# Rescheduling the sample DeltaNet step among the last two gate projection units, the hand-over into the branch projections, and the first residual load

A Trainium2 kernel in raw Bass, reviewed for correctness before it was run.

## The reference

~~~python
import math
import jax, jax.numpy as jnp
from jax import lax
import numpy as np
D_MODEL = 1024
BATCH = 1
SEQ = 1024
DEPTH = 1
DEC_BATCH = 8
DEC_SEQ = 1
PAST_LEN = 1024
PAGE_SIZE = 128
DIL_GROUPS = ((128, 1), (512, 4), (2048, 16))
N_GROUPS = len(DIL_GROUPS)
HEADS_PER_GROUP = 4
ATT_HEADS = N_GROUPS * HEADS_PER_GROUP
ATT_HEAD_DIM = 64
ATT_WIDTH = ATT_HEADS * ATT_HEAD_DIM
ATT_OUT_WIDTH = HEADS_PER_GROUP * ATT_HEAD_DIM
ALIBI_EXP = 8.0
DN_HEADS = 4
DN_HEAD_DIM = 128
DN_WIDTH = DN_HEADS * DN_HEAD_DIM
DN_CONV = 4
DN_CHUNK = 64
DT_MIN = 1e-3
DT_MAX = 1e-1
D_FF = 2816
FFN_CONV = 3
DEEPNORM_ALPHA = (2 * DEPTH) ** 0.25
DEEPNORM_BETA = (8 * DEPTH) ** -0.25
LN_EPS = 1e-5
RMS_EPS = 1e-6
OFF_DN_QKV = 3 * ATT_WIDTH
OFF_DN_Z = OFF_DN_QKV + 3 * DN_WIDTH
OFF_DN_BETA = OFF_DN_Z + DN_WIDTH
OFF_DN_A = OFF_DN_BETA + DN_HEADS
OFF_GATE = OFF_DN_A + DN_HEADS
IN_WIDTH = OFF_GATE + 2 * D_MODEL
kernel_name = 'hybrid_dilated_attn_gated_deltanet_convffn_deepnorm_step'
def _layer_norm(x, g, b):
    xf = x.astype(jnp.float32)
    mu = jnp.mean(xf, axis=-1, keepdims=True)
    var = jnp.mean(jnp.square(xf - mu), axis=-1, keepdims=True)
    return ((xf - mu) * lax.rsqrt(var + LN_EPS) * g.astype(jnp.float32) + b.astype(jnp.float32)).astype(x.dtype)
def _l2norm(x):
    return x * lax.rsqrt(jnp.sum(jnp.square(x), axis=-1, keepdims=True) + RMS_EPS)
def _causal_dwconv(x, w, prev):
    width, t = w.shape[0], x.shape[1]
    xp = jnp.concatenate([prev.astype(x.dtype), x], axis=1)
    out = w[0] * xp[:, :t]
    for j in range(1, width):
        out = out + w[j] * xp[:, j:j + t]
    return out, xp[:, t:]
def _alibi_slopes():
    h = jnp.arange(1, ATT_HEADS + 1, dtype=jnp.float32)
    return jnp.exp2(-ALIBI_EXP * h / ATT_HEADS).reshape(N_GROUPS, HEADS_PER_GROUP)
def _dilated_prompt(q, k, v, window, dilation, slopes):
    b, t, h, e = q.shape
    steps = window // dilation
    n_sub = t // dilation
    n_blk = -(-n_sub // steps)
    pad = n_blk * steps - n_sub
    def to_blocks(a):
        a = a.reshape(b, n_sub, dilation, h, e).transpose(0, 2, 1, 3, 4)
        a = jnp.pad(a, ((0, 0), (0, 0), (0, pad), (0, 0), (0, 0)))
        return a.reshape(b, dilation, n_blk, steps, h, e)
    def with_prev(a):
        prev = jnp.pad(a[:, :, :-1], ((0, 0), (0, 0), (1, 0), (0, 0), (0, 0), (0, 0)))
        return jnp.concatenate([prev, a], axis=3)
    qb = to_blocks(q)
    kb = with_prev(to_blocks(k))
    vb = with_prev(to_blocks(v))
    s = jnp.einsum('brnqhe,brnkhe->brnhqk', qb, kb, preferred_element_type=jnp.float32) * (e ** -0.5)
    qi = jnp.arange(steps)[:, None]
    kj = jnp.arange(2 * steps)[None, :]
    dist = steps + qi - kj
    blk = jnp.arange(n_blk)[:, None, None]
    valid = (dist >= 0) & (dist <= steps) & ((blk > 0) | (kj >= steps))
    bias = -slopes[:, None, None] * (dilation * dist).astype(jnp.float32)
    s = jnp.where(valid[:, None], s + bias, -jnp.inf)
    m = jnp.max(s, axis=-1, keepdims=True)
    p = jnp.exp(s - m)
    l = jnp.sum(p, axis=-1, keepdims=True)
    o = jnp.einsum('brnhqk,brnkhe->brnqhe', (p / l).astype(v.dtype), vb, preferred_element_type=jnp.float32)
    lse = (m + jnp.log(l))[..., 0].transpose(0, 1, 2, 4, 3)
    def from_blocks(a):
        a = a.reshape(b, dilation, n_blk * steps, *a.shape[4:])[:, :, :n_sub]
        return jnp.swapaxes(a, 1, 2).reshape(b, t, *a.shape[3:])
    return from_blocks(o), from_blocks(lse)
def _dilated_step(q, k_ext, v_ext, n_past, window, dilation, slopes):
    b, s_new, h, e = q.shape
    steps = window // dilation
    back = jnp.arange(steps + 1)
    idx = n_past + jnp.arange(s_new)[:, None] - dilation * back[None, :]
    valid = idx >= 0
    idx = jnp.maximum(idx, 0)
    kg = jnp.take(k_ext, idx, axis=1)
    vg = jnp.take(v_ext, idx, axis=1)
    sc = jnp.einsum('bshe,bsihe->bshi', q, kg, preferred_element_type=jnp.float32) * (e ** -0.5)
    bias = -slopes[:, None] * (dilation * back).astype(jnp.float32)
    sc = jnp.where(valid[:, None, :], sc + bias, -jnp.inf)
    m = jnp.max(sc, axis=-1, keepdims=True)
    p = jnp.exp(sc - m)
    l = jnp.sum(p, axis=-1, keepdims=True)
    o = jnp.einsum('bshi,bsihe->bshe', (p / l).astype(v_ext.dtype), vg, preferred_element_type=jnp.float32)
    return o, (m + jnp.log(l))[..., 0]
def _combine_groups(outs, lses):
    w = jax.nn.softmax(jnp.stack(lses, axis=0), axis=0)
    return jnp.sum(w[..., None] * jnp.stack(outs, axis=0), axis=0)
def _delta_chunked(q, k, v, beta, g):
    b, t, h, dk = q.shape
    dv = v.shape[-1]
    c = DN_CHUNK
    nc = t // c
    def chunks(a):
        return a.reshape(b, nc, c, h, a.shape[-1]).transpose(1, 0, 3, 2, 4)
    qc, kc, vc = chunks(q), chunks(k), chunks(v)
    bc = chunks(beta[..., None])
    gcum = jnp.cumsum(chunks(g[..., None])[..., 0], axis=-1)
    tri = jnp.tril(jnp.ones((c, c), dtype=bool))
    tri_strict = jnp.tril(jnp.ones((c, c), dtype=bool), -1)
    decay = jnp.exp(jnp.where(tri, gcum[..., :, None] - gcum[..., None, :], -jnp.inf))
    kk = jnp.einsum('nbhid,nbhjd->nbhij', kc * bc, kc)
    lower = jnp.where(tri_strict, kk * decay, 0.0) + jnp.eye(c, dtype=jnp.float32)
    rhs = jnp.concatenate([vc * bc, kc * bc * jnp.exp(gcum)[..., None]], axis=-1)
    sol = lax.linalg.triangular_solve(lower, rhs, left_side=True, lower=True, unit_diagonal=True)
    u0, wk = sol[..., :dv], sol[..., dv:]
    attn = jnp.einsum('nbhid,nbhjd->nbhij', qc, kc) * decay
    q_dec = qc * jnp.exp(gcum)[..., None]
    k_dec = kc * jnp.exp(gcum[..., -1:] - gcum)[..., None]
    g_last = jnp.exp(gcum[..., -1])
    def step(s, xs):
        u0_, wk_, attn_, qd_, kd_, gl_ = xs
        u = u0_ - jnp.einsum('bhid,bhde->bhie', wk_, s)
        o = jnp.einsum('bhid,bhde->bhie', qd_, s) + jnp.einsum('bhij,bhje->bhie', attn_, u)
        s = s * gl_[..., None, None] + jnp.einsum('bhid,bhie->bhde', kd_, u)
        return s, o
    s0 = jnp.zeros((b, h, dk, dv), jnp.float32)
    s_fin, o = lax.scan(step, s0, (u0, wk, attn, q_dec, k_dec, g_last))
    return o.transpose(1, 0, 3, 2, 4).reshape(b, t, h, dv), s_fin
def _delta_recurrent(q, k, v, beta, g, s0):
    def step(s, xs):
        q_, k_, v_, b_, g_ = xs
        s = s * jnp.exp(g_)[..., None, None]
        u = b_[..., None] * (v_ - jnp.einsum('bhd,bhde->bhe', k_, s))
        s = s + jnp.einsum('bhd,bhe->bhde', k_, u)
        return s, jnp.einsum('bhd,bhde->bhe', q_, s)
    xs = (jnp.swapaxes(q, 0, 1), jnp.swapaxes(k, 0, 1), jnp.swapaxes(v, 0, 1),
          jnp.swapaxes(beta, 0, 1), jnp.swapaxes(g, 0, 1))
    s_fin, o = lax.scan(step, s0, xs)
    return jnp.swapaxes(o, 0, 1), s_fin
def _deltanet(qkv_pre, z, b_raw, a_raw, conv_prev, s_prev, w_conv, a_log, dt_bias, w_norm):
    bsz, t = qkv_pre.shape[:2]
    qkv, conv_new = _causal_dwconv(qkv_pre, w_conv, conv_prev)
    qkv = jax.nn.silu(qkv.astype(jnp.float32)).reshape(bsz, t, 3, DN_HEADS, DN_HEAD_DIM)
    q = _l2norm(qkv[:, :, 0]) * (DN_HEAD_DIM ** -0.5)
    k = _l2norm(qkv[:, :, 1])
    v = qkv[:, :, 2]
    beta = jax.nn.sigmoid(b_raw.astype(jnp.float32))
    g = -jnp.exp(a_log.astype(jnp.float32)) * jax.nn.softplus(a_raw.astype(jnp.float32) + dt_bias.astype(jnp.float32))
    if s_prev is None:
        o, s_new = _delta_chunked(q, k, v, beta, g)
    else:
        o, s_new = _delta_recurrent(q, k, v, beta, g, s_prev.astype(jnp.float32))
    zf = z.astype(jnp.float32).reshape(bsz, t, DN_HEADS, DN_HEAD_DIM)
    o = o * lax.rsqrt(jnp.mean(jnp.square(o), axis=-1, keepdims=True) + RMS_EPS) * w_norm.astype(jnp.float32) * jax.nn.silu(zf)
    return o.reshape(bsz, t, DN_WIDTH).astype(qkv_pre.dtype), conv_new, s_new.astype(qkv_pre.dtype)
def _conv_ffn(h, prev, w_up, w_conv, b_conv, w_down):
    up = h @ w_up
    a, gate = up[..., :D_FF], up[..., D_FF:]
    a_c, buf_new = _causal_dwconv(a, w_conv, prev)
    return (jax.nn.gelu(a_c + b_conv) * gate) @ w_down, buf_new
def _layer(x, kv_prev, dn_conv_prev, dn_s_prev, ffn_prev, lp):
    b, t, _ = x.shape
    prompt = kv_prev is None
    if prompt:
        dn_conv_prev = jnp.zeros((b, DN_CONV - 1, 3 * DN_WIDTH), x.dtype)
        ffn_prev = jnp.zeros((b, FFN_CONV - 1, D_FF), x.dtype)
    proj = x @ lp['w_in']
    qkv_a = proj[..., :OFF_DN_QKV].reshape(b, t, 3, N_GROUPS, HEADS_PER_GROUP, ATT_HEAD_DIM)
    slopes = _alibi_slopes()
    outs, lses, kv_new = [], [], []
    for gi, (window, dil) in enumerate(DIL_GROUPS):
        q, k, v = qkv_a[:, :, 0, gi], qkv_a[:, :, 1, gi], qkv_a[:, :, 2, gi]
        kv = jnp.stack([k, v], axis=2)
        if prompt:
            o, lse = _dilated_prompt(q, k, v, window, dil, slopes[gi])
            keep = min(window, t)
            kv_new.append(kv[:, t - keep:])
        else:
            n_past = kv_prev[gi].shape[1]
            kv_ext = jnp.concatenate([kv_prev[gi].astype(x.dtype), kv], axis=1)
            o, lse = _dilated_step(q, kv_ext[:, :, 0], kv_ext[:, :, 1], n_past, window, dil, slopes[gi])
            kv_new.append(kv_ext[:, -n_past:])
        outs.append(o)
        lses.append(lse)
    o_att = _combine_groups(outs, lses).reshape(b, t, ATT_OUT_WIDTH).astype(x.dtype)
    o_dn, dn_conv_new, dn_s_new = _deltanet(
        proj[..., OFF_DN_QKV:OFF_DN_Z], proj[..., OFF_DN_Z:OFF_DN_BETA],
        proj[..., OFF_DN_BETA:OFF_DN_A], proj[..., OFF_DN_A:OFF_GATE],
        dn_conv_prev, dn_s_prev, lp['w_dn_conv'], lp['dn_a_log'], lp['dn_dt_bias'], lp['dn_onorm_w'])
    gate = jax.nn.sigmoid(proj[..., OFF_GATE:].astype(jnp.float32))
    merged = gate[..., :D_MODEL] * (o_att @ lp['w_att_out']) + gate[..., D_MODEL:] * (o_dn @ lp['w_dn_out'])
    mix = merged.astype(x.dtype) @ lp['w_o']
    h = _layer_norm(DEEPNORM_ALPHA * x + mix, lp['ln1_g'], lp['ln1_b'])
    f, ffn_new = _conv_ffn(h, ffn_prev, lp['w_up'], lp['w_ffn_conv'], lp['b_ffn_conv'], lp['w_down'])
    y = _layer_norm(DEEPNORM_ALPHA * h + f, lp['ln2_g'], lp['ln2_b'])
    return y, (kv_new[0], kv_new[1], kv_new[2], dn_conv_new, dn_s_new, ffn_new)
def setup_inputs(seed: int = 0) -> dict:
    key = jax.random.key(seed)
    ks = jax.random.split(key, 24)
    f32 = jnp.float32
    def nrm(k, shape, scale):
        return jax.random.normal(k, shape, f32) * scale
    lw = [min(w, PAST_LEN) for w, _ in DIL_GROUPS]
    def kv_shape(n):
        return (DEPTH, DEC_BATCH, n, 2, HEADS_PER_GROUP, ATT_HEAD_DIM)
    dt = jnp.exp(jax.random.uniform(ks[11], (DEPTH, DN_HEADS), f32, math.log(DT_MIN), math.log(DT_MAX)))
    return {
        'x_prompt': nrm(ks[0], (BATCH, SEQ, D_MODEL), 1.0),
        'x_sample': nrm(ks[1], (DEC_BATCH, DEC_SEQ, D_MODEL), 1.0),
        'cache_kv_w128': nrm(ks[2], kv_shape(lw[0]), 1.0),
        'cache_kv_w512': nrm(ks[3], kv_shape(lw[1]), 1.0),
        'cache_kv_w2048': nrm(ks[4], kv_shape(lw[2]), 1.0),
        'state_dn_conv': nrm(ks[5], (DEPTH, DEC_BATCH, DN_CONV - 1, 3 * DN_WIDTH), 1.0),
        'state_dn_S': nrm(ks[6], (DEPTH, DEC_BATCH, DN_HEADS, DN_HEAD_DIM, DN_HEAD_DIM), 0.3),
        'state_ffn_conv': nrm(ks[7], (DEPTH, DEC_BATCH, FFN_CONV - 1, D_FF), 1.0),
        'w_in': nrm(ks[8], (DEPTH, D_MODEL, IN_WIDTH), D_MODEL ** -0.5),
        'w_dn_conv': nrm(ks[9], (DEPTH, DN_CONV, 3 * DN_WIDTH), DN_CONV ** -0.5),
        'dn_a_log': jnp.log(jax.random.uniform(ks[10], (DEPTH, DN_HEADS), f32, 1.0, 16.0)),
        'dn_dt_bias': dt + jnp.log(-jnp.expm1(-dt)),
        'dn_onorm_w': 1.0 + nrm(ks[12], (DEPTH, DN_HEAD_DIM), 0.02),
        'w_att_out': nrm(ks[13], (DEPTH, ATT_OUT_WIDTH, D_MODEL), ATT_OUT_WIDTH ** -0.5 * DEEPNORM_BETA),
        'w_dn_out': nrm(ks[14], (DEPTH, DN_WIDTH, D_MODEL), DN_WIDTH ** -0.5 * DEEPNORM_BETA),
        'w_o': nrm(ks[15], (DEPTH, D_MODEL, D_MODEL), D_MODEL ** -0.5 * DEEPNORM_BETA),
        'ln1_g': 1.0 + nrm(ks[16], (DEPTH, D_MODEL), 0.02),
        'ln1_b': nrm(ks[17], (DEPTH, D_MODEL), 0.02),
        'w_up': nrm(ks[18], (DEPTH, D_MODEL, 2 * D_FF), D_MODEL ** -0.5),
        'w_ffn_conv': nrm(ks[19], (DEPTH, FFN_CONV, D_FF), FFN_CONV ** -0.5),
        'b_ffn_conv': nrm(ks[20], (DEPTH, D_FF), 0.02),
        'w_down': nrm(ks[21], (DEPTH, D_FF, D_MODEL), D_FF ** -0.5 * DEEPNORM_BETA),
        'ln2_g': 1.0 + nrm(ks[22], (DEPTH, D_MODEL), 0.02),
        'ln2_b': nrm(ks[23], (DEPTH, D_MODEL), 0.02),
    }
def reference(x_prompt, x_sample, cache_kv_w128, cache_kv_w512, cache_kv_w2048, state_dn_conv,
              state_dn_S, state_ffn_conv, w_in, w_dn_conv, dn_a_log, dn_dt_bias, dn_onorm_w,
              w_att_out, w_dn_out, w_o, ln1_g, ln1_b, w_up, w_ffn_conv, b_ffn_conv, w_down,
              ln2_g, ln2_b):
    def layer_params(l):
        return {'w_in': w_in[l], 'w_dn_conv': w_dn_conv[l], 'dn_a_log': dn_a_log[l],
                'dn_dt_bias': dn_dt_bias[l], 'dn_onorm_w': dn_onorm_w[l], 'w_att_out': w_att_out[l],
                'w_dn_out': w_dn_out[l], 'w_o': w_o[l], 'ln1_g': ln1_g[l], 'ln1_b': ln1_b[l],
                'w_up': w_up[l], 'w_ffn_conv': w_ffn_conv[l], 'b_ffn_conv': b_ffn_conv[l],
                'w_down': w_down[l], 'ln2_g': ln2_g[l], 'ln2_b': ln2_b[l]}
    yp, ys = x_prompt, x_sample
    p_states, s_states = [], []
    for l in range(DEPTH):
        lp = layer_params(l)
        yp, st_p = _layer(yp, None, None, None, None, lp)
        p_states.append(st_p)
        ys, st_s = _layer(ys, (cache_kv_w128[l], cache_kv_w512[l], cache_kv_w2048[l]),
                          state_dn_conv[l], state_dn_S[l], state_ffn_conv[l], lp)
        s_states.append(st_s)
    def stacked(states, i):
        return jnp.stack([st[i] for st in states], axis=0)
    return (yp, ys,
            stacked(p_states, 0), stacked(p_states, 1), stacked(p_states, 2),
            stacked(p_states, 3), stacked(p_states, 4), stacked(p_states, 5),
            stacked(s_states, 0), stacked(s_states, 1), stacked(s_states, 2),
            stacked(s_states, 3), stacked(s_states, 4), stacked(s_states, 5))
_drawn_inputs = setup_inputs
def setup_inputs(seed=0):
    import zlib
    import numpy as np
    out = dict(_drawn_inputs(seed))
    spreads = {}
    factors = {'dn_onorm_w': 94.533,
     'ln1_g': 2.725,
     'ln1_b': 2.711,
     'b_ffn_conv': 8.0,
     'ln2_g': 22.248,
     'ln2_b': 22.95,
     'w_att_out': 3.276}
    for name, (base, spread) in spreads.items():
        noise = np.random.default_rng([zlib.crc32(name.encode()), seed]).standard_normal(out[name].shape)
        drawn = base * np.exp(spread * noise) if base else spread * noise
        out[name] = __import__('jax').numpy.asarray(drawn.astype(out[name].dtype))
    for name, factor in factors.items():
        out[name] = (out[name] * factor).astype(out[name].dtype)
    return out
~~~

## The kernel before

This version passed the check below.

Parts that the change does not touch are left out, as marked.

~~~python
import numpy as np
import concourse.bass as bass
from concourse import mybir
from collections import namedtuple
from contextlib import ExitStack
F32 = mybir.dt.float32
F32R = mybir.dt.float32r
ALU = mybir.AluOpType
ACT = mybir.ActivationFunctionType
AX = mybir.AxisListType
P = 128
D_MODEL, SEQ, SAMPLES = 1024, 1024, 8
D_FF = 2816
DIL = ((128, 1), (512, 4), (2048, 16))
GROUPS, HPG, HD = 3, 4, 64
ATT_W = GROUPS * HPG * HD
DN_H, DN_D = 4, 128
TOK = SEQ + SAMPLES
THIRDS = 3
TW = TOK // THIRDS
KT = D_MODEL // P
FT = D_FF // P
OFF_DN = 3 * ATT_W
OFF_Z = OFF_DN + 3 * DN_H * DN_D
OFF_BA = OFF_Z + DN_H * DN_D
OFF_GATE = OFF_BA + 2 * DN_H
ALPHA = 2.0 ** 0.25
LN_EPS, RMS_EPS = 1e-5, 1e-6
NEG = -1e30
N_CONSTS = 3
CONV_PARTS = ((0, 2 * TW, 2), (2 * TW, SEQ, 3))
CONV_STEPS = 4 * len(CONV_PARTS)
SAMPLE_STEPS = 7
FFN_STEPS = 12
QUAD_STEPS = 6
SMALL_0, SMALL_S = 5, 19
BLOCKS = 8
TILES = SEQ // P
PAST = (128, 512, 1024)
SKEYS = (8, 8, 4)
SK = sum(SKEYS)
X_PIECES = ((0, 1), (1, 2), (2, 4), (4, 8))
U_BLK = 10
U_DN = 18
U_Z = U_DN + 12
U_GATE = U_Z + DN_H
U_BRANCH = U_GATE + 16
EARLY = 4
GATE_UNITS = 16
BESIDE_TILE = (2, 1, 1, 1, 1, 1, 1, 1, 1)
BESIDE_SAMPLES = GATE_UNITS - EARLY - sum(BESIDE_TILE)
U_MIX = U_BRANCH + KT
U_FFN = U_MIX + KT
PIECES = (8, 8, 6)
SPOTS, SPOT = 4, TW // 4
PAIRS = KT // 2
LAST_USED = 3 * (U_FFN - U_BRANCH + len(PIECES) * KT)
PLAIN = 2
QUADS = FT - PLAIN
U_DOWN = U_FFN + 2 * PLAIN
U_LAST = U_DOWN + (len(PIECES) - 1) * KT
U_QUAD = U_LAST + KT
UNITS = U_QUAD + 2 * QUADS
TH, TQ = TOK // 2, TOK // 4
KH = KT // 2
PRODUCTS = 7
EVICTS = 7
C_ID, C_DNW, C_FFW, C_FFB, C_G1, C_B1, C_G2, C_B2, C_INV, C_ON, C_R, C_FOLD, C_END = np.cumsum(
    [0, P, 12 * 4, FT * 3, FT, KT, KT, KT, KT, 1, 1, P, 8]).tolist()
HB = P // 2
QB = HB // 2
D_TRI, D_NEG, D_ONE, D_LEV, D_IDQ, D_END = np.cumsum([0, P, P, P, 5 * QB, QB]).tolist()
# ... lines 73 to 75 left out
def build(nc, I, O):
    ctx = ExitStack()
    with ctx:
        def sem(name):
            return ctx.enter_context(nc.semaphore(name))
        def held(stack, name, shape, dt=F32):
            return stack.enter_context(nc.sbuf_tensor(name, shape, dt))
        att_scr = nc.dram_tensor("att_scr", [GROUPS, SEQ, HPG * 66], F32).ap()
        dn_scr = nc.dram_tensor("dn_scr", [16, P, TOK], F32).ap()
        g_scr = nc.dram_tensor("g_scr", [TILES, DN_H * P], F32).ap()
        gate_scr = nc.dram_tensor("gate_scr", [16, P, TOK], F32).ap()
        tok_scr = nc.dram_tensor("tok_scr", [12, SEQ, P], F32).ap()
        hid_scr = nc.dram_tensor("hid_scr", [FT, P, TOK], F32).ap()
        v_scr = nc.dram_tensor("v_scr", [DN_H * SAMPLES, P], F32).ap()
        res_scr = nc.dram_tensor("res_scr", [P, KT, TOK], F32).ap()
# ... lines 91 to 127 left out
        with middle:
# ... lines 129 to 136 left out
            ET = held(middle, "ET", [P, 4, P])
# ... lines 138 to 208 left out
        U = ctx.enter_context(nc.psum_tensor("U", [P, 3, 512], F32))
        B34 = ctx.enter_context(nc.psum_tensor("B34", [P, 2, 512], F32))
        B56 = ctx.enter_context(nc.psum_tensor("B56", [P, 2, 512], F32))
        B7 = ctx.enter_context(nc.psum_tensor("B7", [P, 512], F32))
# ... lines 213 to 287 left out
        GT = (0, 12, 6)
        S_FILLS = (5, 3, 21, 33, 4)
        ALL_QKV = 3 * U_DN
# ... lines 291 to 346 left out
        LO, HI = slice(0, HB), slice(HB, P)
        QUARTER = [slice(n * QB, (n + 1) * QB) for n in range(4)]
# ... lines 349 to 352 left out
        QUARTERS = 18
        LEVELS = 6
        class Beside:
# ... lines 356 to 358 left out
            def run(self, n):
# ... lines 360 to 365 left out
                self.c = end
            def rest(self):
                self.run(QUARTERS * self.units)
        def tiles():
# ... lines 370 to 373 left out
        FILLS = {1: (0, 0, 4, 0, (1, 0, 1, 0, 0, 1), (1, 1, 1, 1, 0, 0)), 2: (0, 0, 8, 0, (2, 0, 2, 0, 0, 2), (2, 2, 2, 2, 0, 0))}
# ... lines 375 to 380 left out
        HALF_STATE = SAMPLES // 2 * P
        MIX_SLICE = 3 * U_MIX
        MIX_USED = 3 * (U_MIX - U_BRANCH)
        MIX_PAIRS = {17: ((0, 0), (0, 1)), 18: ((0, 2),), 19: ((0, 3),), 20: ((1, 0),), 21: ((1, 1),), 22: ((1, 2),)}
        MIX_AFFINE = {19: ((0, 0), (0, 1)), 20: ((0, 2), (0, 3)), 21: ((1, 0),), 22: ((1, 1),), 23: ((1, 2),)}
# ... lines 386 to 396 left out
        LAST_PAIRS = {13: ((0, 0),), 14: ((0, 1),), 16: ((0, 2), (0, 3)), 19: ((1, 0),), 20: ((1, 1),), 21: ((1, 2),)}
        LAST_AFFINE = {14: ((0, 0),), 15: ((0, 1),), 17: ((0, 2), (0, 3)), 20: ((1, 0),), 21: ((1, 1),), 22: ((1, 2),)}
        LN_CENTRED = (PAIRS, THIRDS * PAIRS + PAIRS)
        LAST_SUMS = {5: (0, 1), 6: (2, 3), 7: (4, 5), 8: (6, 7), 15: (14, 15), 16: (), 22: (21, 22), 23: (23,)}
        SUMMED = {}
# ... lines 402 to 406 left out
        LN_BANKS = ((B34[:, 0, :], B34[:, 1, :]), (B56[:, 0, :], B56[:, 1, :]), (B34[:, 0, :], B34[:, 1, :]))
        OPEN_A, OPEN_B = (U[:, 0, 0:TW], U[:, 2, 0:TW], U[:, 0, 0:TW]), (U[:, 1, 0:TW], B7[:, 0:TW], U[:, 2, 0:TW])
# ... lines 409 to 417 left out
        FINAL = QUADS - 1
        BANK_X, BANK_Y, BANK_Z = B34[:, :, 0:TQ], B56[:, :, 0:TQ], U[:, 0:2, 0:TQ]
# ... lines 420 to 427 left out
        SLOT = (0, 1, 4, 2, 3, 5, 6)
# ... lines 429 to 436 left out
        SOURCE = ((B11, 0), (T2, 2), (B21, 0), (T1, 1), (T3, 3), (T4, 4), (B22, 0))
        LEFT = tuple((block_of(hh, r, c), block_of(hl, r, c)) if i is None else (s_of(xh, i), s_of(xl, i))
                     for i, r, c in ((None, 0, 0), (1, 0, 0), (None, 0, 1), (0, 0, 0), (2, 0, 0), (None, 1, 1), (3, 0, 0)))
        OPENING = (0, 1, 2, 3, 4, 6, 5)
        HID_ROWS = ((2, 4), (0, 2), (4, 6), (6, 8))
        HID_ORDER = tuple(k for a, b in HID_ROWS for k in range(a, b))
# ... lines 443 to 447 left out
        INTO = (BANK_X, BANK_Y, BANK_X, BANK_Z, BANK_Y, BANK_X, BANK_Z)
        block = ctx.enter_context(nc.Block())
        @block.sync
        def _(sp):
            sp.dma_start(stage[:, 0, :], I["wu"][0]).then_inc(w_in[0], 16)
            for i, (a, b) in enumerate(X_PIECES):
                sp.dma_start(xraw[:, a:b, :], I["xT"][:, a:b, :]).then_inc(x_in[i], 16)
            sp.dma_start(stage[:, 1, :], I["wu"][1]).then_inc(w_in[1], 16)
            def load(u, par):
# ... lines 457 to 462 left out
            def kv_out():
                sp.wait_ge(taken, ALL_QKV)
                for grp in range(GROUPS):
                    keep = min(DIL[grp][0], SEQ)
# ... lines 467 to 481 left out
            for b, par, g, n, prev, kind in blocks_of(sp):
# ... lines 483 to 502 left out
                if g == 0:
                    sp.dma_start(att_scr[0][bass.ds(b * P, P), :], src).then_inc(o_stored[par], 16)
                elif g == 1:
                    dst = att_scr[1].rearrange("(i d) c -> d i c", d=4)
                    sp.dma_start(dst[bass.ds(n[0], 1), par * P:(par + 1) * P, :].squeeze(0), src).then_inc(
# ... lines 508 to 525 left out
            def gate_out(u, par):
                sp.wait_ge(taken, (u + 1) * 3)
                sp.dma_start(gate_scr[bass.ds(u - U_GATE, 1)].squeeze(0), gth[:, par, :]).then_inc(gate_stored[par], 16)
            def qk_rows(t):
# ... lines 530 to 535 left out
            def decays(t):
                sp.dma_start(ET[:].rearrange("p h q -> p (h q)"), g_scr[t:t + 1, :].to_broadcast([P, DN_H * P])).then_inc(
                    g_in, 16)
            load(U_GATE + 2, 0)
# ... lines 540 to 580 left out
            def gates_of(f, par):
                sp.dma_start(gates[:, par, :, :], gate_scr[bass.ds(f * 2, 2)].rearrange("g p t -> p g t")).then_inc(
                    gates_in[par], 16)
            sp.wait_ge(of_low, TILES)
            sp.wait_ge(state_stored, 16)
            sp.dma_start(sin[:], dn_scr[:, :, SEQ:TOK].rearrange("f p b -> p f b")).then_inc(ds_in, 16)
            for h in range(DN_H):
                sp.dma_start(sS[:, h], I["sS"][:, h]).then_inc(state_in[h], 16)
            for par in (0, 1):
                sp.wait_ge(gate_stored[par], 16 * 2)
            gates_of(0, 0)
            gates_of(1, 1)
            for u in range(U_BRANCH - BESIDE_SAMPLES, U_BRANCH):
                load(u + 2, u % 2)
                if u + 1 < U_BRANCH:
                    gate_out(u, u % 2)
            since(sp, v_rows, 1)
            sp.dma_start(v_scr, vrow[:]).then_inc(v_out.sem, 16)
            gate_out(U_BRANCH - 1, (U_BRANCH - 1) % 2)
            since(sp, v_out, 16)
            sp.dma_start(v_wide, v_scr.rearrange("(o r) c -> o (r c)", o=1).to_broadcast([P, DN_H * SAMPLES * P])).then_inc(v_spread, 16)
            for par in (0, 1):
                sp.wait_ge(gate_stored[par], 16 * TILES)
            sp.wait_ge(of_low, TILES + 1)
            def x_of(f, n):
                sp.dma_start(acc[:, bass.ds(f, n), :], I["xT"][:, bass.ds(f, n), :]).then_inc(acc_in, 16)
            sp.dma_start(acc[:, 0:2, :], I["xT"][:, 0:2, :]).then_inc(x_first.sem, 16)
            def state_out(h):
                sp.wait_ge(ds_new, 2 * h + 2)
                sp.dma_start(O["sS"][:, h], sS[:, h]).then_inc(state_stored, 16)
            for f, par, _ in peeled(0, KT - 2):
                load(f + (U_BRANCH + 2), par)
                sp.wait_ge(merged, f * 3 + 3)
                gates_of(f + 2, par)
                if f >= DN_H - 1:
                    state_out(f - (DN_H - 1))
            load(KT - 2 + (U_BRANCH + 2), 0)
            state_out(DN_H - 1)
            load(KT - 1 + (U_BRANCH + 2), 1)
            sp.wait_ge(state_stored, 16 * (1 + DN_H))
            x_of(2, 3)
            x_of(5, 3)
            sp.dma_start(fstate[:], I["fstate"]).then_inc(fstate_in, 16)
            for u, par, _ in pairs(sp, U_MIX + 2, U_FFN - U_MIX):
                load(u, par)
            half = PAST[2] // 2
            parts = ((2, 0, half), (2, half, PAST[2] - 1), (1, 0, PAST[1] - 1), (0, 0, PAST[0] - 1))
            def shift_out(n):
                g, a, b = parts[n % len(parts)]
                x = n // len(parts)
                sp.dma_start(O[f"shift{g}"][x:x + 1, a:b], I[f"cache{g}"][x:x + 1, 1 + a:1 + b, :]).then_inc(shifted, 16)
            def quad_load(w):
                for c in range(2):
                    sp.dma_start(stage[:, c, :], I["wu"][U_QUAD + 2 * w + c]).then_inc(quad_in.sem, 16)
            def hidden_out(F):
                sp.wait_ge(f_prod, (F + 2) * THIRDS)
                sp.dma_start(hid_scr[F], cc[:]).then_inc(hid_out.sem, 16)
            def hidden_in(n, f0, dst):
                sp.dma_start(dst, hid_scr[f0:f0 + dst.shape[1]].rearrange("f p t -> p f t")).then_inc(hid_in[n].sem, 16)
            def res_in(n, a, b):
                sp.dma_start(acc[:, a:b, :], res_scr[:, a:b, :]).then_inc(res_back[n].sem, 16)
            load(U_FFN + 2, 0)
            load(U_FFN + 3, 1)
            sp.wait_ge(ln_aff, THIRDS * PAIRS)
            sp.dma_start(res_scr, acc[:]).then_inc(res_saved.sem, 16)
            hidden_out(0)
            sp.wait_ge(w_lo, U_DOWN)
# ... lines 648 to 689 left out
            for j in range(THIRDS):
                for q in range(PAIRS):
                    sp.wait_ge(ln_aff, (THIRDS + j) * PAIRS + q + 1)
                    sp.dma_start(O["y"][:, two(q), third(j)], acc[:, two(q), third(j)]).then_inc(y_stored, 16)
            sp.wait_ge(y_stored, 16 * THIRDS * PAIRS)
            sp.wait_ge(ftail_stored, 16)
            sp.wait_ge(shifted, 16 * (2 + 4 * SAMPLES))
        @block.gpsimd
        def _(pool):
# ... lines 699 to 708 left out
            def inverse_root(x, n):
                pool.wait_ge(ss_ready, n)
                nc.gpsimd.tensor_tensor(x, x, mhalf[0:x.shape[0], 0:x.shape[1]], ALU.pow).then_inc(rs_ready, 1)
            nc.gpsimd.memset(mhalf[:], -0.5)
            nc.gpsimd.memset(phalf[:], 0.5).then_inc(half_set, 1)
# ... lines 714 to 721 left out
            for i, u, units in tiles():
# ... lines 723 to 726 left out
                if i > 0:
                    out_root(i - 1)
            for u in range(U_BRANCH - BESIDE_SAMPLES, U_BRANCH):
                low(u + 1, (u + 1) % 2)
                if u == U_BRANCH - BESIDE_SAMPLES:
                    inverse_root(s64[0:64, 1, 0:1], 1)
            inverse_root(s64[0:32, 1, 1:2], 2)
            def root(ln, j):
                pool.wait_ge(ln_var, ln * THIRDS + j + 1)
                nc.gpsimd.tensor_tensor(lst[0:SPOT, j, 8:12], lst[0:SPOT, j, 4:8], mhalf[0:SPOT, 0:SPOTS], ALU.pow).then_inc(
                    ln_root, 1)
            def h_lows(j, q):
                pool.wait_ge(h_high, j * PAIRS + q + 1)
                nc.gpsimd.tensor_tensor(hl[:, two(q), third(j)], acc[:, two(q), third(j)], hh[:, two(q), third(j)].bitcast(F32),
                                        ALU.subtract).then_inc(h_low, 1)
            def key_values(h):
# ... lines 743 to 798 left out
        def _(pe):
# ... lines 800 to 894 left out
            def quarter(u, par, j, c):
                if c == 0:
                    pe.wait_ge(taken, u * 3 + (j - 2))
                for m in range(4 * c, 4 * c + 4):
                    a, x = ((wh, xh), (wl, xh), (wh, xl))[m % 3]
# ... lines 900 to 953 left out
            for n in range(3):
                ins = nc.tensor.matmul(B7[0:SAMPLES, 256:260], ident[0:SAMPLES, 0:SAMPLES], self_s[:, n, :],
                                       start=False, stop=n == 2)
            step(ins)
            beside.run(S_FILLS[4])
            pe.wait_ge(samp_dve, 5)
            for n in range(2):
                ins = nc.tensor.matmul(B34[:, 1, n * SAMPLES:(n + 1) * SAMPLES], o8[:, n * P:(n + 1) * P],
                                       ident[0:SAMPLES, 0:SAMPLES], start=True, stop=True)
            step(ins)
            beside.rest()
            heads = [(h, slice(h * P, (h + 1) * P)) for h in range(DN_H)]
            def turned(t):
                pe.wait_ge(on_ready, t + 1)
                for h, c in heads:
                    ins = nc.tensor.transpose(B7[:, c], of[:, h, :], ident)
                ins.then_inc(on_done, 1)
            def state_read(t):
# ... lines 972 to 998 left out
            for i, u, units in tiles():
# ... lines 1000 to 1004 left out
                if i == TILES:
# ... lines 1006 to 1009 left out
                    outputs(TILES - 1)
                    beside.rest()
                    turned(TILES - 1)
                    break
# ... lines 1014 to 1024 left out
                for lv in range(LEVELS):
# ... lines 1026 to 1030 left out
                    if lv < LEVELS - 2:
                        for h, n, r, c in quarter_blocks():
                            ins = nc.tensor.matmul(B56[r, 1, c], Lb[(lv + 1) % 2][r, h, :], X[r, h, :], start=True,
                                                   stop=True)
                    elif lv == LEVELS - 2:
                        for h, n, r, c in quarter_blocks((0, 2)):
                            ins = nc.tensor.matmul(B56[QUARTER[n + 1], 1, c], Lo32[r, h, :], X[r, h, :], start=True,
# ... lines 1038 to 1048 left out
                    if lv == 5:
# ... lines 1050 to 1052 left out
                        for n in range(2):
                            ins = nc.tensor.transpose(B34[:, 0, n * P:(n + 1) * P], ao[:].rearrange(
                                "p h e -> p (h e)")[:, n * P:(n + 1) * P], ident)
                        ins.then_inc(ao_done, 1)
                    if lv not in (1, 5) or i == 0 and lv == 1:
                        beside.run(f_level[lv] + (2 if i == 0 and lv in (1, 3, 4) else 0))
                    pe.wait_ge(y_taken, i * LEVELS + (lv + 1))
                    pe.wait_ge(xt_ready, i * (LEVELS + 1) + (lv + 1))
                    if lv == 0:
                        after(pe, of_ready, i - 1)
                    if lv < LEVELS - 2:
                        for h, n, r, c in quarter_blocks():
                            ins = nc.tensor.matmul(B7[r, c], Y[r, h, :], XTq[r, h, :], start=True, stop=True)
                    elif lv == LEVELS - 2:
                        for h, n, r, c in quarter_blocks((1,)):
                            ins = nc.tensor.matmul(B56[r, 0, c], XTq[r, h, :], Y[r, h, :], start=True, stop=True)
                        ins.then_inc(z_done, 1)
                        for h, n, r, c in quarter_blocks((1, 3)):
                            ins = nc.tensor.matmul(B7[QUARTER[n - 1], c], Y[r, h, :], XTq[r, h, :], start=True, stop=True)
                    else:
                        for h in range(DN_H):
                            ins = nc.tensor.matmul(B7[LO, h * HB:(h + 1) * HB], Yw[HI, h, :], XTf[HI, h, HB:P],
                                                   start=True, stop=True)
                    ins.then_inc(zt_done, 1)
                    beside.run(f_scan[lv])
                beside.rest()
            beside = Beside(U_BRANCH - BESIDE_SAMPLES, (U_BRANCH - BESIDE_SAMPLES) % 2, BESIDE_SAMPLES, quarter, start_unit)
            beside.run(12)
            pe.wait_ge(of_low, TILES)
            pe.wait_ge(ds_dve, 1)
            nc.tensor.matmul(B34[:, 0, 0:64], dcst[0:SAMPLES, D_ONE:D_ONE + P],
                             sdiag[:].rearrange("s x b h -> s (x b h)"), start=True, stop=True).then_inc(ds_pe, 1)
            beside.run(3)
            pe.wait_ge(ds_act, 2)
            one = dcst[:, D_ONE:D_ONE + 1]
            nc.tensor.matmul(B34[0:64, 1, 0:1], s64[:, 0, :], one, start=True, stop=True).then_inc(ds_pe, 1)
            beside.run(3)
            pe.wait_ge(rs_ready, 1)
            nc.tensor.matmul(B34[:, 1, 64:128], s64[0:64, 1, 0:1].to_broadcast([64, P]), ident[0:64, 0:64], start=True,
                             stop=True).then_inc(ds_pe, 1)
            beside.run(3)
            pe.wait_ge(ds_dve, 2)
            nc.tensor.matmul(B7[:, 64:96], dcst[:, D_ONE:D_ONE + P], s64[:, 4, 0:32], start=True, stop=True)
            both = s64[:, 2, :].rearrange("p (x c) -> p c x", x=2)
            for h in range(DN_H):
                pe.wait_ge(state_in[h], 32)
                for b in range(SAMPLES):
                    col = h * SAMPLES + b
                    ins = nc.tensor.matmul(B7[:, 2 * col:2 * col + 2], sS[:, h, b, :], both[:, col, :], start=True, stop=True)
            ins.then_inc(ds_prod, 1)
            beside.run(4)
            since(pe, v_ready, 1)
            nc.tensor.transpose(B56[0:32, 1, 0:P], s64[:, 6, 0:32], ident).then_inc(v_turned_out, 1)
            pe.wait_ge(ds_act, 3)
            nc.tensor.matmul(B7[0:32, 128:129], s64[:, 0, 0:32], one, start=True, stop=True).then_inc(ds_pe, 1)
            beside.run(4)
            pe.wait_ge(rs_ready, 2)
            nc.tensor.matmul(B7[:, 160:192], s64[0:32, 1, 1:2].to_broadcast([32, P]), ident[0:32, 0:32], start=True,
                             stop=True).then_inc(ds_pe, 1)
            beside.rest()
            dbank = (B34[:, 0, :], B34[:, 1, :], B56[:, 0, :])
            pe.wait_ge(taken, 3 * U_BRANCH)
            def branch(f, par, skip_wait):
                u = f + U_BRANCH
                pe.wait_ge(w_lo, u + 1)
                for j in range(THIRDS):
                    if not skip_wait:
                        pe.wait_ge(merged, f * 3 + (j - 2))
                    elif j == 2:
                        pe.wait_ge(of_low, TILES + 1)
                    products(U[:, j, 0:TW], par, j, [(k, k) for k in range(2)], (oh, ol))
                    products(dbank[j][:, 0:TW], par, j, [(k, k) for k in range(2, 6)], (oh, ol)).then_inc(slice_done, 1)
            for f in range(2):
                branch(f, f, f == 0)
            for f, par, _ in pairs(pe, 2, KT - 2):
                branch(f, par, False)
            pe.wait_ge(m_low, 3 * KT - 3)
            spread = LN_BANKS
            def ln_stats(ln, j):
                pe.wait_ge(ln_sum, ln * THIRDS + j + 1)
                for n, src in enumerate((total, power)):
                    for w in range(SPOTS):
                        a, c = j * TW + w * SPOT, 8 * j + n * SPOTS + w
                        ins = nc.tensor.matmul(B7[0:SPOT, c:c + 1], src[:, a:a + SPOT], cst[:, C_INV:C_INV + 1],
                                               start=True, stop=True)
                ins.then_inc(ln_stat, 1)
                if j == 2:
                    pe.wait_ge(ln_cent, LN_CENTRED[ln])
                nc.tensor.matmul(spread[j][0][:, 0:TW], inv[:], total[:, third(j)], start=True, stop=True).then_inc(ln_mean, 1)
            def ln_spread(ln, j):
                pe.wait_ge(ln_root, ln * THIRDS + j + 1)
                for w in range(SPOTS):
                    ins = nc.tensor.matmul(spread[j][1][:, w * SPOT:(w + 1) * SPOT],
                                           lst[0:SPOT, j, 8 + w:9 + w].to_broadcast([SPOT, P]), ident[0:SPOT, 0:SPOT],
                                           start=True, stop=True)
                ins.then_inc(ln_wide, 1)
# ... lines 1149 to 1296 left out
        def _(act):
            act.dma_start(wba[:], I["wba"]).then_inc(wba_in, 16)
            act.dma_start(cst[:], I["cst"]).then_inc(consts_in, 16)
            act.dma_start(sconv[:], I["sconv"]).then_inc(consts_in, 16)
            act.dma_start(bac[:], I["bac"].to_broadcast([P, 2, DN_H])).then_inc(consts_in, 16)
            def high(u, par):
                act.wait_ge(w_in[par], (u - par) * 8 + 16)
                after(act, slice_done, u * 3 - 3)
                nc.scalar.activation(wh[:, par, :], stage[:, par, :], ACT.Copy).then_inc(w_hi, 1)
            def take(u, j, dst):
                act.wait_ge(slice_done, u * 3 + (j + 1))
                nc.scalar.activation(dst, U[:, j, 0:TW], ACT.Copy).then_inc(taken, 1)
            high(0, 0)
            for i, (a, b) in enumerate(X_PIECES):
# ... lines 1311 to 1333 left out
            for b, par, g, n, prev, kind in blocks_of(act, next_bias):
# ... lines 1335 to 1374 left out
                elif kind == "z":
                    act.wait_ge(taken, u * 3 + 3)
                    act.wait_ge(rows_turned, 12)
                    nc.scalar.activation(thb[:], pre[:, par, 3:3 + TOK], ACT.Tanh, scale=0.5).then_inc(conv_tanh, 1)
# ... lines 1379 to 1383 left out
            def quarter(u, par, j, c):
                if c == 5:
                    act.wait_ge(slice_done, u * 3 + (j + 1))
                    if j == 0:
                        after(act, gate_stored[par], (u - (U_GATE + par)) * 8)
                    nc.scalar.activation(gth[:, par, third(j)], U[:, j, 0:TW], ACT.Tanh, scale=0.5).then_inc(taken, 1)
            beside = Beside(U_GATE, 0, EARLY, quarter, start_unit)
            act.wait_ge(samp_pe, 1)
# ... lines 1392 to 1435 left out
            squares(0)
            beside.rest()
            def decayed_out(t):
                act.wait_ge(ks_done, t + 1)
                after(act, of_low, t)
                for h in range(DN_H):
                    ins = nc.scalar.activation(of[:, h, :], B34[:, 1, h * P:(h + 1) * P], ACT.Identity, bias=0.0,
# ... lines 1443 to 1471 left out
            for i, u, units in tiles():
# ... lines 1473 to 1475 left out
                if i == TILES:
# ... lines 1477 to 1481 left out
                    out_squares(TILES - 1)
                    beside.rest()
                    out_high(TILES - 1)
                    break
# ... lines 1486 to 1510 left out
                    if i > 0 and lv == 3:
                        update_of(i - 1)
                    beside.run(f_level[lv] + (2 if i == 0 and lv in (1, 3, 4) else 0))
                    if lv == 0:
                        act.wait_ge(ae_ready, i + 1)
                        nc.scalar.activation(amx[:, 1:4, :], amx[:, 1:4, :], ACT.Exp).then_inc(ae_exp, 1)
                    beside.run(f_scan[lv])
                    if lv == 2:
                        key_sides(i)
                    if lv == 3 and i + 1 < TILES:
                        decay_of(i + 1)
                    if lv == 4:
                        start_unit(last, last % 2)
                    if lv == 5:
                        value_sides(i)
                if i > 0:
                    out_squares(i - 1)
                act.wait_ge(ao_done, i + 1)
                nc.scalar.activation(oh[:, 0:2, i * P:(i + 1) * P], B34[:, 0, 0:256].rearrange(
                    "p (n k) -> p n k", n=2), ACT.Copy).then_inc(ao_high, 1)
                if i + 1 < TILES:
                    squares(i + 1)
                beside.rest()
            beside = Beside(U_BRANCH - BESIDE_SAMPLES, (U_BRANCH - BESIDE_SAMPLES) % 2, BESIDE_SAMPLES, quarter, start_unit)
            beside.run(12)
            nc.scalar.activation(babuf[0:SAMPLES, 6, TILES, :], babuf[0:SAMPLES, 1, TILES, :], ACT.Exp).then_inc(
                ds_act, 1)
            beside.run(3)
            act.wait_ge(ds_in, 16)
            nc.scalar.activation(s64[:, 0, :], sin[:, 0:8, :].rearrange("p h b -> p (h b)"), ACT.Square,
                                 scale=0.5).then_inc(ds_act, 1)
            beside.run(10)
            act.wait_ge(ds_o, 1)
            nc.scalar.activation(s64[:, 0, 0:32], s64[:, 6, 32:64], ACT.Square).then_inc(ds_act, 1)
            act.wait_ge(v_turned_out, 1)
            nc.scalar.activation(vrow[:], B56[0:32, 1, 0:P], ACT.Copy).then_inc(v_rows.sem, 1)
            beside.rest()
            act.wait_ge(of_ready, TILES + 1)
            nc.scalar.activation(oh[:, 2:6, SEQ:TOK], sof[:], ACT.Copy).then_inc(of_high, 1)
            def merge_high(f):
                for j in range(THIRDS):
                    act.wait_ge(merged, f * 3 + (j + 1))
                    nc.scalar.activation(xh[:, bass.ds(f, 1), third(j)].squeeze(1), cc[:, third(j)], ACT.Copy,
                                         scale=0.5).then_inc(m_high, 1)
            def decay_states(h):
                act.wait_ge(ds_prod, 1)
                for b in range(SAMPLES):
                    col, state = h * SAMPLES + b, sS[:, h, b, :]
                    ins = nc.scalar.activation(state, state, ACT.Copy, scale=s64[:, 3, 32 + col:33 + col])
                ins.then_inc(ds_scaled, 1)
            for f, par, _ in peeled(0, KT):
                high(f + (U_BRANCH + 1), 1 - par)
                if f < DN_H:
                    decay_states(f)
                merge_high(f)
            def square(f, j, s, count):
                act.wait_ge(used, count)
                dst = power[:, third(j)] if f == 0 else ab[:, s % 3 * TW:(s % 3 + 1) * TW]
                nc.scalar.activation(dst, acc[:, f, third(j)], ACT.Square).then_inc(ln_sq, 1)
            def affine(ln, j, q):
                act.wait_ge(ln_cent, (ln * THIRDS + j) * PAIRS + q + 1)
                for f in (2 * q, 2 * q + 1):
                    g, b = (C_G1, C_B1) if ln == 0 else (C_G2, C_B2)
                    ins = nc.scalar.activation(acc[:, f, third(j)], acc[:, f, third(j)], ACT.Identity,
                                               bias=cst[:, b + f:b + f + 1], scale=cst[:, g + f:g + f + 1])
                ins.then_inc(ln_aff, 1)
                if ln == 0:
                    act.wait_ge(ln_aff, j * PAIRS + q + 1)
                    act.wait_ge(slice_done, MIX_SLICE + 2 * KT + 4 + 2 * j)
                    nc.scalar.activation(hh[:, two(q), third(j)], acc[:, two(q), third(j)], ACT.Copy).then_inc(h_high, 1)
            def mix_high(f):
                act.wait_ge(w_in[f % 2], (U_MIX + f - f % 2) * 8 + 16)
# ... lines 1583 to 1708 left out
        def _(dve):
# ... lines 1710 to 1761 left out
            for b, par, g, n, prev, kind in blocks_of(dve):
                parts = 2 if prev else 1
                u = b + U_BLK
                dve.wait_ge(taken, 3 * 6 if g == 0 else ALL_QKV)
                after(dve, s_done, b)
                t = GT[g]
# ... lines 1768 to 1789 left out
                if kind == "dn":
# ... lines 1791 to 1794 left out
                    for a, z, slices in CONV_PARTS:
                        dve.wait_ge(taken, u * 3 + slices)
                        cv.link(nc.vector.tensor_scalar(cb[:, a:z], pre[:, par, a + 3:z + 3], dnw[3], None, ALU.mult))
                        for i in (2, 1, 0):
# ... lines 1799 to 1831 left out
            CACHED = ((0, 2), (2, 1), (3, 2))
# ... lines 1833 to 1962 left out
            def out_low(t):
                dve.wait_ge(of_high, t + 1)
                nc.vector.tensor_tensor(ol[:, 2:6, t * P:(t + 1) * P], of[:], oh[:, 2:6, t * P:(t + 1) * P].bitcast(F32),
                                        ALU.subtract).then_inc(of_low, 1)
            key_norms(0)
            for i, _, _ in tiles():
# ... lines 1969 to 1983 left out
                for lv in range(LEVELS):
# ... lines 1985 to 2008 left out
                    if lv == 0:
# ... lines 2010 to 2014 left out
                        nc.vector.tensor_tensor(amx[:, 1:4, :], abuf[:, :, :, 65], amx[:, 0, :].unsqueeze(1)
                                                .to_broadcast([P, 3, 4]), ALU.subtract).then_inc(ae_ready, 1)
                        query_norms(i)
                    if lv == 1 and i > 0:
# ... lines 2019 to 2042 left out
                if i + 1 < TILES:
                    key_norms(i + 1)
            dve.wait_ge(of_low, TILES)
            dve.wait_ge(ds_in, 16)
            dve.wait_ge(ds_act, 2)
# ... lines 2048 to 2050 left out
            nc.vector.tensor_tensor(sdiag[:, 1], eye8, by_b(babuf[0:SAMPLES, 6, TILES, :]), ALU.mult).then_inc(ds_dve, 1)
            dve.wait_ge(ds_pe, 2)
            nc.vector.tensor_scalar(s64[0:64, 1, 0:1], B34[0:64, 1, 0:1], RMS_EPS, None, ALU.add).then_inc(ss_ready, 1)
            st.link(nc.vector.tensor_scalar(s64[:, 3, :].rearrange("p (x h b) -> p x b h", x=2, h=DN_H),
                                            B34[:, 0, 0:64].rearrange("p (x b h) -> p x b h", x=2, h=DN_H), 1.0, None,
                                            ALU.mult))
            dve.wait_ge(ds_pe, 3)
            qk = sin[:, 0:8, :].rearrange("p h b -> p (h b)")
            st.link(nc.vector.scalar_tensor_tensor(s64[:, 2, :], qk, 0.5, B34[:, 1, 64:128], ALU.mult, ALU.mult))
            nc.vector.tensor_scalar(s64[:, 5, 0:32], sin[:, 8:12, :].rearrange("p h b -> p (h b)"), 0.5, None, ALU.mult)
            st.link(nc.vector.tensor_scalar(s64[:, 2, 0:32], s64[:, 2, 0:32], DN_D ** -0.5, None, ALU.mult))
            nc.vector.tensor_tensor(s64[:, 4, 0:32], s64[:, 2, 0:32], s64[:, 2, 32:64], ALU.mult).then_inc(ds_dve, 1)
            dve.wait_ge(ds_dve, 2)
            dve.wait_ge(ds_prod, 1)
# ... lines 2065 to 2067 left out
            st.link(nc.vector.tensor_tensor(s64[:, 7, 0:32], s64[:, 5, 0:32], s64[:, 4, 32:64], ALU.subtract))
            nc.vector.tensor_tensor(s64[:, 6, 0:32], s64[:, 7, 0:32], strength, ALU.mult).then_inc(v_ready.sem, 1)
            st.link(nc.vector.tensor_tensor(s64[:, 7, 32:64], read[:, 0, :], decay, ALU.mult))
            since(dve, v_ready, 1)
            st.link(nc.vector.tensor_tensor(s64[:, 4, 32:64], B7[:, 64:96], s64[:, 6, 0:32], ALU.mult))
            nc.vector.tensor_tensor(s64[:, 6, 32:64], s64[:, 7, 32:64], s64[:, 4, 32:64], ALU.add).then_inc(ds_o, 1)
            dve.wait_ge(ds_o, 1)
            dve.wait_ge(ds_pe, 4)
            nc.vector.tensor_scalar(s64[0:32, 1, 1:2], B7[0:32, 128:129], 1.0 / DN_D, RMS_EPS, ALU.mult, ALU.add).then_inc(
                ss_ready, 1)
            dve.wait_ge(ds_pe, 5)
            st.link(nc.vector.tensor_copy(s64[:, 5, 32:64], B7[:, 160:192]))
            hb = lambda ap: ap.rearrange("p (h b) -> p h b", h=DN_H)
# ... lines 2081 to 2084 left out
            nc.vector.tensor_tensor(ol[:, 2:6, SEQ:TOK], sof[:], oh[:, 2:6, SEQ:TOK].bitcast(F32),
                                    ALU.subtract).then_inc(of_low, 1)
            dbank = (B34[:, 0, :], B34[:, 1, :], B56[:, 0, :])
            for par in (0, 1):
                dve.wait_ge(gate_stored[par], 16 * TILES)
            dve.wait_ge(of_low, TILES + 1)
            def new_states(h, half):
                since(dve, k_spread, h + 1)
# ... lines 2093 to 2096 left out
            for f, par, i in peeled(0, KT):
                dve.wait_ge(gates_in[par], (f - par) * 8 + 16)
                after(dve, m_low, f * 3)
                for j in range(THIRDS):
                    dve.wait_ge(slice_done, (f + U_BRANCH) * 3 + (j + 1))
                    u = U[:, j, 0:TW]
                    nc.vector.scalar_tensor_tensor(u, gates[:, par, 0, third(j)], 1.0, u, ALU.add, ALU.mult).then_inc(half_merged, 1)
# ... lines 2104 to 2232 left out
            def quad_conv(w, between=None):
                F = w + PLAIN
# ... lines 2235 to 2470 left out
OUTS = {"kv0": (P, 4, 136), "kv1": (P, 4, 520), "kv2": (P, 4, TOK), "dnconv": (P, 12, 11), "shift0": (SAMPLES, 127, 512),
# ... lines 2472 to 2489 left out
def kernel(**inputs):
# ... lines 2491 to 2494 left out
    ins = {name[3:]: nc.dram_tensor(name, a.shape, mybir.dt.from_np(a.dtype), kind="ExternalInput").ap()
           for name, a in arrays.items()}
    outs = {name: nc.dram_tensor("out_" + name, shape, F32, kind="ExternalOutput").ap() for name, shape in OUTS.items()}
# ... lines 2498 to 2502 left out
~~~

## The change

The change aims to shorten the stretch where the eight samples' DeltaNet state is read while the last two gate units fill the tensor engine's gaps. Gate quarters are spread between the 32 small state products, and the scalar engine computes the sample squares earlier. The first branch slice then starts before the output root arrives, each slice waiting only for its own U bank to be drained. The first two rows of the residual are fetched after the first merge step, so they do not delay the weight and gate loads.

~~~diff
--- before.py
+++ after.py
@@ -603,16 +603,17 @@
                 sp.wait_ge(gate_stored[par], 16 * TILES)
             sp.wait_ge(of_low, TILES + 1)
             def x_of(f, n):
                 sp.dma_start(acc[:, bass.ds(f, n), :], I["xT"][:, bass.ds(f, n), :]).then_inc(acc_in, 16)
-            sp.dma_start(acc[:, 0:2, :], I["xT"][:, 0:2, :]).then_inc(x_first.sem, 16)
             def state_out(h):
                 sp.wait_ge(ds_new, 2 * h + 2)
                 sp.dma_start(O["sS"][:, h], sS[:, h]).then_inc(state_stored, 16)
             for f, par, _ in peeled(0, KT - 2):
                 load(f + (U_BRANCH + 2), par)
                 sp.wait_ge(merged, f * 3 + 3)
                 gates_of(f + 2, par)
+                if f == 0:
+                    sp.dma_start(acc[:, 0:2, :], I["xT"][:, 0:2, :]).then_inc(x_first.sem, 16)
                 if f >= DN_H - 1:
                     state_out(f - (DN_H - 1))
             load(KT - 2 + (U_BRANCH + 2), 0)
             state_out(DN_H - 1)
@@ -1076,51 +1077,55 @@
                     ins.then_inc(zt_done, 1)
                     beside.run(f_scan[lv])
                 beside.rest()
             beside = Beside(U_BRANCH - BESIDE_SAMPLES, (U_BRANCH - BESIDE_SAMPLES) % 2, BESIDE_SAMPLES, quarter, start_unit)
-            beside.run(12)
+            beside.run(13)
             pe.wait_ge(of_low, TILES)
             pe.wait_ge(ds_dve, 1)
             nc.tensor.matmul(B34[:, 0, 0:64], dcst[0:SAMPLES, D_ONE:D_ONE + P],
                              sdiag[:].rearrange("s x b h -> s (x b h)"), start=True, stop=True).then_inc(ds_pe, 1)
-            beside.run(3)
+            beside.run(2)
             pe.wait_ge(ds_act, 2)
             one = dcst[:, D_ONE:D_ONE + 1]
             nc.tensor.matmul(B34[0:64, 1, 0:1], s64[:, 0, :], one, start=True, stop=True).then_inc(ds_pe, 1)
-            beside.run(3)
+            beside.run(2)
             pe.wait_ge(rs_ready, 1)
             nc.tensor.matmul(B34[:, 1, 64:128], s64[0:64, 1, 0:1].to_broadcast([64, P]), ident[0:64, 0:64], start=True,
                              stop=True).then_inc(ds_pe, 1)
-            beside.run(3)
+            beside.run(2)
             pe.wait_ge(ds_dve, 2)
             nc.tensor.matmul(B7[:, 64:96], dcst[:, D_ONE:D_ONE + P], s64[:, 4, 0:32], start=True, stop=True)
             both = s64[:, 2, :].rearrange("p (x c) -> p c x", x=2)
             for h in range(DN_H):
                 pe.wait_ge(state_in[h], 32)
                 for b in range(SAMPLES):
+                    if b % 2 == 0 and h + b > 0:
+                        beside.run(1)
                     col = h * SAMPLES + b
                     ins = nc.tensor.matmul(B7[:, 2 * col:2 * col + 2], sS[:, h, b, :], both[:, col, :], start=True, stop=True)
             ins.then_inc(ds_prod, 1)
-            beside.run(4)
+            beside.rest()
             since(pe, v_ready, 1)
             nc.tensor.transpose(B56[0:32, 1, 0:P], s64[:, 6, 0:32], ident).then_inc(v_turned_out, 1)
             pe.wait_ge(ds_act, 3)
             nc.tensor.matmul(B7[0:32, 128:129], s64[:, 0, 0:32], one, start=True, stop=True).then_inc(ds_pe, 1)
-            beside.run(4)
-            pe.wait_ge(rs_ready, 2)
-            nc.tensor.matmul(B7[:, 160:192], s64[0:32, 1, 1:2].to_broadcast([32, P]), ident[0:32, 0:32], start=True,
-                             stop=True).then_inc(ds_pe, 1)
-            beside.rest()
+            def root_spread():
+                pe.wait_ge(rs_ready, 2)
+                nc.tensor.matmul(B7[:, 160:192], s64[0:32, 1, 1:2].to_broadcast([32, P]), ident[0:32, 0:32], start=True,
+                                 stop=True).then_inc(ds_pe, 1)
             dbank = (B34[:, 0, :], B34[:, 1, :], B56[:, 0, :])
-            pe.wait_ge(taken, 3 * U_BRANCH)
             def branch(f, par, skip_wait):
                 u = f + U_BRANCH
                 pe.wait_ge(w_lo, u + 1)
                 for j in range(THIRDS):
                     if not skip_wait:
                         pe.wait_ge(merged, f * 3 + (j - 2))
-                    elif j == 2:
-                        pe.wait_ge(of_low, TILES + 1)
+                    else:
+                        if j == 1:
+                            root_spread()
+                        pe.wait_ge(taken, 3 * U_BRANCH - 2 + j)
+                        if j == 2:
+                            pe.wait_ge(of_low, TILES + 1)
                     products(U[:, j, 0:TW], par, j, [(k, k) for k in range(2)], (oh, ol))
                     products(dbank[j][:, 0:TW], par, j, [(k, k) for k in range(2, 6)], (oh, ol)).then_inc(slice_done, 1)
             for f in range(2):
                 branch(f, f, f == 0)
@@ -1531,16 +1536,15 @@
                 if i + 1 < TILES:
                     squares(i + 1)
                 beside.rest()
             beside = Beside(U_BRANCH - BESIDE_SAMPLES, (U_BRANCH - BESIDE_SAMPLES) % 2, BESIDE_SAMPLES, quarter, start_unit)
-            beside.run(12)
+            beside.run(11)
             nc.scalar.activation(babuf[0:SAMPLES, 6, TILES, :], babuf[0:SAMPLES, 1, TILES, :], ACT.Exp).then_inc(
                 ds_act, 1)
-            beside.run(3)
             act.wait_ge(ds_in, 16)
             nc.scalar.activation(s64[:, 0, :], sin[:, 0:8, :].rearrange("p h b -> p (h b)"), ACT.Square,
                                  scale=0.5).then_inc(ds_act, 1)
-            beside.run(10)
+            beside.run(QUARTERS * BESIDE_SAMPLES - 12)
             act.wait_ge(ds_o, 1)
             nc.scalar.activation(s64[:, 0, 0:32], s64[:, 6, 32:64], ACT.Square).then_inc(ds_act, 1)
             act.wait_ge(v_turned_out, 1)
             nc.scalar.activation(vrow[:], B56[0:32, 1, 0:P], ACT.Copy).then_inc(v_rows.sem, 1)
~~~

## The check

The check is the build for the chip, then a run in the instruction-level simulator with its race detector on. The run must end, and the outputs must be finite and agree with the reference within bounds. The ways it can end:

A. it passes
B. a data race: two accesses to the same memory (SBUF, PSUM or DRAM) that nothing orders, a PSUM bank conflict among them
C. a semaphore race: a wait that different increments can meet, or an increment or clear that is not ordered with a wait and can change what the wait sees
D. deadlock or hang: instructions wait on each other for ever, whether the build finds the cycle, the simulator stops, or the run times out
E. NaN or inf turns up in an output or on the way
F. wrong values: finite, but they differ from the reference by more than the check allows
G. a read of memory that was never written or still holds another tile's data, or an access out of bounds
H. the build refuses the kernel: no space, an operand or instruction that the hardware rules do not allow, or a check of the builder such as low-precision accumulation
I. the chip stops the program with an error

## The review, before the run

**Quarter counts.** `BESIDE_SAMPLES` is 16 - 4 - 10 = 2, so there are 36 quarters, with thirds ending at indices 5, 11, 17, 23, 29 and 35.
- The tensor engine runs 13 + 2 + 2 + 2 = 19. It then runs 15 single quarters, since `b % 2 == 0 and h + b > 0` holds 16 - 1 times, giving 34. `beside.rest()` does the last two.
- The scalar engine runs 11 + 24 = 35, and `rest()` does index 35. Both sides cover all 36 once.

**Deadlock.** U_BRANCH is 50, so the two units are 48 and 49.
- `ds_act` 2 now needs only the third at index 5. The tensor engine has issued 13 quarters before it waits on `ds_dve` 1. Index 12 needs `taken` 144, which belongs to earlier units.
- `rs_ready` 1 is now awaited after 17 quarters, with unit 48 unfinished; before it was 18. Pool runs `low(49)` first. That needs `high(49)`, whose slice wait is `u * 3 - 3` = 144, so unit 48 is not required. The body of `low` is hidden. It would hang only if it asked for 147, which double buffering by parity does not call for.
- Index 18 needs `w_lo` for unit 49 and `taken` 145; both are already available.
- `high(50)` needs `slice_done` 147. Index 17 is issued before the wait on `ds_dve` 2, so this is reached.
- The scalar engine holds back only the last third until `ds_o` and `v_turned_out`. No tensor wait before those needs it: index 30 wants `taken` 147. There is no cycle.
- `root_spread()` comes before slice 1. `rs_ready` 2 follows `ds_pe` 4, which is issued before the branch. Pool's `low(50)` ahead of it depends on nothing later. `ds_pe` 5 then frees `of_ready`, `of_high` and `of_low` TILES+1, the last of which, among the first branch's slices, only slice 2 awaits.

**U banks.** `3 * U_BRANCH - 2 + j` gives 148, 149 and 150, exactly the drain of thirds 0, 1 and 2 of unit 49. Only the scalar engine's in-order drains appear to raise `taken`.

**Other PSUM banks.**
- Slice 0 now writes `B34[:, 0, :]` before the root. Its last reader is the vector copy to `s64[:, 3, :]`, linked ahead of `ds_dve` 2, which the tensor engine has awaited.
- Slice 1 writes `B34[:, 1, :]`, last read before the same increment.
- Slice 2 uses bank `B56[:, 0, :]`; the scalar engine's `vrow` copy reads bank `B56[:, 1, :]`.
- The vector reads of B7 overlap only tensor writes to U, B34 and B56. The write to `B7[:, 160:192]` follows `rs_ready` 2, hence follows the read of column 128.
- Interleaved state products hit B7 while the open accumulation is in U. The Trainium skill's PSUM page limits a start's clearing to its own bank, so the partial sums survive.

**Operands.** Slices 0 and 1 read tokens 0 to 687. Those come from prompt tiles covered by `pe.wait_ge(of_low, TILES)`. Sample columns 1024 to 1031 lie only in slice 2.

**Scalar-side reuse.** The first Square still waits for `ds_in`. The second write to `s64[:, 0, 0:32]` waits for `ds_o`, which follows the product that read the old values. `ins` at `ds_prod` is still the last state product. `vrow` is now written after all gate products have been issued.

**Residual load.** `peeled` yields plain integers here, as the existing `f >= DN_H - 1` test shows, so the load is issued once. Writing `acc[:, 0:2, :]` later cannot hit an older reader. Consumers use the `x_first` mark. A hang would need its wait before merge step 0 completes; that is not suggested by the visible code.

**Least trust:** the hidden `low` and `start_unit` bodies against the wait at 17 quarters, then the hidden users of `x_first`.

Shapes, layouts and arithmetic are unchanged.

A 86%, B 5%, C 2%, D 4%, E 0.5%, F 1%, G 0.5%, H 0.5%, I 0.5%

Forecast: A

## The result

The version passed the check. It also gave the right result on a Trainium2 chip.

## Which parts matter

Each of these was run through the same check:

- the change without its part at lines 607 to 615 (from `sp.dma_start(acc[:, 0:2, :], I["xT"][:, 0:2, :]).then_inc(x_first.sem,`) of the kernel before: passed the check
- the change without its part at lines 1080 to 1085 (from `beside.run(12)`) of the kernel before: passed the check
- the change without its part at lines 1108 to 1122 (from `beside.run(4)`) of the kernel before: passed the check

## Why

**U bank hand-over.** Each branch slice overwrites a bank that the last gate unit used. U_BRANCH is 18 + 12 + 4 + 16 = 50 and `take`-style drains add one to `taken` per third. Unit 49 therefore brings it to 148, 149 and 150. The line `pe.wait_ge(taken, 3 * U_BRANCH - 2 + j)` asks for exactly these, bank by bank. An offset one lower would leave that order to other waits: `ds_act` 3 for slices 0 and 1, since the scalar engine issues their drains before the Square that raises it, and `of_low` TILES + 1 for slice 2, which follows `of_high`, raised after the scalar engine's `beside.rest()`.

**Quarter split.** BESIDE_SAMPLES is 16 − 4 − 10 = 2, so there are 36 quarters. The tensor engine runs 13 + 2 + 2 + 2 = 19, then 15 between state products, then two in `beside.rest()`. The scalar engine runs 11 + 24 and then one. The gate thirds end at indices 5, 11, 17, 23, 29 and 35.

The scalar engine holds back only index 35 until `act.wait_ge(ds_o, 1)`. The tensor engine's last bank wait in these units, at index 30, needs `taken` 147. That value comes from the scalar engine's index 17, ahead of the hold. Holding the scalar engine back before index 17 would close a cycle: the tensor engine would stop at index 30 or earlier and never raise `ds_prod`, which `ds_o` needs.

**Open accumulation beside the state products.** The gate sums are open in U while the `start=True` products write B7. By the Trainium skill's PSUM page, a start clears status bits only in its own bank, so the sums survive. `ins` is still the last state product when `ins.then_inc(ds_prod, 1)` runs, because the last statement of the loop body binds it to that product. Rebinding `ins` to a quarter's matmul would have moved that mark.

**Branch banks used earlier.** Slice 0 now writes `B34[:, 0, :]` before the output root arrives. The vector engine's copy into `s64[:, 3, :]` and its read of `B34[:, 1, 64:128]` both precede the second `ds_dve` increment, which the tensor engine has awaited. Slice 2 takes bank 0 of B56, while the `vrow` copy reads bank 1.

**Root and sample columns.** `root_spread()` stands ahead of slice 1, and `rs_ready` 2 follows `ds_pe` 4, which is raised before the branch. Its `ds_pe` 5 lets the vector and scalar engines finish the sample outputs. Only slice 2 (columns 688 to 1031) holds sample columns, and it waits for `of_low` TILES + 1. Placing the root after slice 2's wait would have made the tensor engine wait for a result that depends on its own later instruction.

**Residual load.** It moves behind `sp.wait_ge(merged, f * 3 + 3)` at f = 0, is issued once, and still raises `x_first`. A user needed for the first three merges would have hung; the pass shows there is none.

**What the runs show.** The full version passed the check and gave the right result on a Trainium2 chip. It also passed with each of three parts put back: the residual load, the first two quarter counts (12 + 3 against 13 + 2, the same 15), and the branch hand-over. So none of these three is needed for the others to be correct.

**Not settled.** Putting back the state-loop interleaving, the later quarter counts or the scalar-side change alone was not run. The slips named above were not run either. The bodies of `Beside.run`, `start_unit` and `low`, the users of `x_first`, and the producers of the attention rows of `ol` are left out, so those orders rest on the passing runs. Whether the change saves time is not shown.

## On a chip

The check counts a PSUM bank conflict that nothing orders as a data race, and it passed. The stated chip run gave the right result as well; nothing shown covers repeated runs or the time gained.

## The review in hindsight

The forecast was right. The deciding step was working the thresholds out as numbers: `taken` 148, 149 and 150 against the three U banks, and "index 30 wants `taken` 147" against the single third that the scalar engine holds back. That closed both the race and the cycle. The check of B34's last readers against `ds_dve` 2 did the same for the slices that now start early.

One step claimed more than the printed lines show. "Those come from prompt tiles covered by `pe.wait_ge(of_low, TILES)`" is shown for rows 2 to 5, since `out_low` writes `ol[:, 2:6, ...]`. Slices 0 and 1 also read rows 0 and 1, the attention part, whose high half raises `ao_high` and whose low half is in lines left out. Since slice 0 no longer waits for the root, that order deserved its own line or a mark as unseen. The passing check shows it holds.

The review was fair in naming the hidden `low` and `start_unit` bodies and the users of `x_first` as the least trusted places.

## What to carry to other kernels

When filler work is redistributed between engines, recount each engine's share to the same total, and find the first piece one engine holds back and compare it with the highest count the other needs before it can release that hold. When one wait for a whole unit becomes a wait per bank, derive each threshold from the drain of that bank, and look up the last reader of every other bank that is now written sooner. By the skill's PSUM page, a matmul with the start flag may stand amid an open accumulation only if it writes another bank or another quadrant, or the sum is lost.
